# Transformer layer with gated linear attention, sparse attention and adaptive modulation

A Trainium2 kernel in Tile, and a series of changes to it. Each change is traced through the code, then its result is given.

The kernel runs one layer for a 1,024-token prompt and eight 8-token samples: modulation vectors, compressed cache keys and values, projections, gated linear attention, block-sparse attention and a feed-forward network. Most matmul operands are split on the Scalar and Vector engines (GpSimd in place of Vector for some feed-forward weights) into high and low parts, and `mm3` sums three products in PSUM banks taken by tag from pool `ps`. Weights stream through the `wr`, `wh` and `wl` slots of pool `wp`; `raw_unit` reuses the same seven slots for cache pages and for `w_ada` units. `ada_chunk` fills `self.ada` in twelve chunks, four in `first_phase` and eight between the steps of the generator `sample`. Semaphores and slot waits are generated from the recorded accesses to each tile.

## The inputs

The reference program's inputs, by name, type and shape:

~~~text
x_prompt: float32 [1, 1024, 1024]
x_sample: float32 [8, 8, 1024]
cache_kv: float32 [1, 160, 128, 4, 2, 64]
state_win: float32 [1, 8, 512, 2, 2, 64]
state_gla: float32 [1, 8, 4, 64, 128]
page_table: int32 [8, 16]
c_prompt: float32 [1, 1024]
c_sample: float32 [8, 1024]
norm_mix_pre: float32 [1, 1024]
norm_mix_post: float32 [1, 1024]
norm_ffn_pre: float32 [1, 1024]
norm_ffn_post: float32 [1, 1024]
w_ada: float32 [1, 1024, 6144]
b_ada: float32 [1, 6144]
w_in: float32 [1, 1024, 2856]
gla_w_gate: float32 [1, 16, 256]
gla_b_gate: float32 [1, 256]
gla_norm: float32 [1, 128]
cmp_pos: float32 [1, 2, 32, 64]
cmp_w1: float32 [1, 2, 32, 64, 256]
cmp_b1: float32 [1, 2, 256]
cmp_w2: float32 [1, 2, 256, 64]
cmp_b2: float32 [1, 2, 64]
w_out: float32 [1, 1024, 1024]
w_up: float32 [1, 1024, 4096]
w_down: float32 [1, 4096, 1024]
~~~

## The kernel

This version passes the check below. Parts that the changes do not touch are left out, as marked.

~~~python
from contextlib import ExitStack
from itertools import cycle, islice, product
import numpy as np
import concourse.bass as bass
import concourse.tile as tile
from concourse import mybir
F32 = mybir.dt.float32
F32R = mybir.dt.float32r
I32 = mybir.dt.int32
AF = mybir.ActivationFunctionType
OP = mybir.AluOpType
AX = mybir.AxisListType
D = 1024
NP = 1024
NS = 64
NT = NP + NS
EPS = 1e-6
BIG = 1e30
SLOPES = [2.0 ** -(h + 1) for h in range(8)]
CHUNKS = [(0, 384, 384), (384, 384, 384), (768, 256, 320)]
TILES = [(128 * i, 128) for i in range(8)] + [(NP, NS)]
SW, SS = (8, 7, 5, 4), (8, 7, 5, 4)
H2 = [(0, 256), (256, 128), (384, 128), (512, 256), (768, 320)]
SAMPLE_WORK = 10 + 4 * 28 + 8 * 3
STEPS = (SAMPLE_WORK, 16)
PARTS = [(0, 256, 256), (256, 256, 256), (512, 256, 256), (768, 256, 320)]
def total(part):
    return 2 * sum(8 * t + 8 + 128 * min(t + 1, 5) + 128 * (t + 1) for t in (range(6) if part < 3 else (6, 7)))
def shape_constants():
    c = {}
    p = np.arange(128)
    c["ident"] = np.eye(128, dtype=np.float32)
    r = np.arange(-896, 128)
    d = p[:, None] - r[None, :]
    big = {}
    big["m_sel"] = np.where(d >= 0, -d, -BIG).astype(np.float32)
    d = p[:, None] - np.arange(128)[None, :] + 512
    big["m_old"] = np.where(d <= 512, -d, -BIG).astype(np.float32)
    r = np.arange(-56, 8)
# ... lines 40 to 42 left out
    c["nslope"] = np.tile(-np.array(SLOPES, np.float32)[None, :], (128, 1))
# ... lines 44 to 63 left out
def sample_constants():
# ... lines 65 to 67 left out
    sl = np.array(SLOPES, np.float32)[kvh * 4 + g]
    row = np.arange(128)
    lt = (t[None, :] == row[:, None]).astype(np.float32)
    lt[8] = 1
    c["l_t"] = lt
# ... lines 73 to 97 left out
    c["blk"] = np.tile(np.where(np.arange(34) < 32, 64.0 * np.arange(34) - 2048, 0)[None, :], (128, 1)).astype(np.float32)
# ... lines 99 to 105 left out
    c["tri33"] = np.tile((s[None, :] < s[:, None]).astype(np.float32).reshape(1, -1), (128, 1))
    forced = np.zeros((1, 34), np.float32)
    forced[0, [0, 31, 32]] = 1
    c["nforced"] = np.tile(1 - forced, (128, 1))
    c["fscore"] = np.tile(1e4 * forced, (128, 1))
    st = np.arange(127) * 16
    bs = np.arange(33) * 64
    ov = np.minimum(st[:, None] + 32, bs[None, :] + 64) - np.maximum(st[:, None], bs[None, :])
    mm = np.zeros((128, 34), np.float32)
    mm[:127, :33] = np.clip(ov, 0, None) / 32
    c["m_map"] = mm
    first = ("l_t", "r_cmp", "r_slc", "r_win", "r_new", "oh_tok", "zero", "s_slope", "s_nslope", "spare")
    c["spare"] = c["zero"]
    return {**{k: c[k] for k in first}, **{k: v for k, v in c.items() if k not in first}}
def constants():
    c, big = shape_constants()
    f, at = {}, {}
    for n, d in (("cst", c), ("cst2", sample_constants()), ("cst3", big)):
        f[n], at[n] = pack(d)
    return f, at
def pack(c):
    at, off = {}, 0
    for k, v in c.items():
        at[k] = (off, v.shape[1])
        off += v.shape[1]
    return np.ascontiguousarray(np.concatenate(list(c.values()), 1)), at
FCOLS = [0, 128, 256, 384] + [1040 + 128 * i for i in range(4)] + [1552 + 128 * i for i in range(4)] \
    + [2064, 2192, 2320, 2576]
def layouts(i):
    f = {}
    x = np.concatenate([i["x_prompt"][0], i["x_sample"].reshape(NS, D)], 0)
    f["xT"] = x.T.reshape(8, 128, NT).transpose(1, 0, 2)
    c = np.concatenate([i["c_prompt"], i["c_sample"]], 0)
    f["cT"] = c.T.reshape(8, 128, 9).transpose(1, 0, 2)
    f["w_ada"] = i["w_ada"][0].reshape(2, 4, 128, 12, 2, 256).transpose(3, 4, 0, 2, 1, 5).reshape(12, 4, 128, 4, 256)
    f["b_ada"] = i["b_ada"].reshape(48, 128).T
    w = i["w_in"][0].reshape(8, 128, 2856).transpose(1, 0, 2)
    f["w_f"] = np.stack([w[:, :, a:a + 128] for a in FCOLS])
    f["w_za"] = np.concatenate([w[:, :, 1024:1040], w[:, :, 2816:2856]], 2)
    f["w_v"] = w[:, :, 512:1024].reshape(128, 2, 4, 2, 256).transpose(3, 1, 0, 2, 4)
    wt = np.concatenate([w[:, :, 2448:2576], w[:, :, 2704:2832]], 2)
    f["w_t"] = wt.reshape(128, 2, 4, 256).transpose(1, 0, 2, 3)
    f["wg"] = np.concatenate([i["gla_w_gate"][0], i["gla_b_gate"]], 0)
    f["w_out"] = i["w_out"][0].reshape(8, 128, 8, 128).transpose(2, 1, 0, 3)
    f["w_up"] = i["w_up"][0].reshape(8, 128, 32, 128).transpose(2, 1, 0, 3)
    f["w_down"] = i["w_down"][0].reshape(8, 4, 128, 4, 256).transpose(0, 3, 2, 1, 4)
    f["cw1"] = i["cmp_w1"][0].reshape(2, 4, 4, 128, 256).transpose(0, 1, 3, 2, 4)
    f["cb1"] = i["cmp_b1"].reshape(1, 2, 256)
    w2 = i["cmp_w2"][0].reshape(2, 2, 128, 64).transpose(2, 0, 1, 3)
    f["cw2"] = np.concatenate([w2, w2], 3)
    norms = [i[n].reshape(8, 128).T for n in ("norm_mix_pre", "norm_mix_post", "norm_ffn_pre", "norm_ffn_post")]
    b2 = i["cmp_b2"][0]
    f["small"] = np.concatenate(
        norms + [i["gla_norm"].reshape(128, 1), np.concatenate([b2[0], b2[0]])[:, None],
                 np.broadcast_to(np.concatenate([b2[1], b2[1]])[None], (128, 128)),
# ... lines 161 to 173 left out
OUTS = {
# ... lines 175 to 177 left out
def assemble(o):
    y = o["yT"].transpose(2, 1, 0).reshape(NT, D)
    rows = np.concatenate([o["okT"].transpose(2, 0, 1), o["ov"][:, None]], 1).reshape(NT, 4, 2, 64)
    win = np.stack([o["kwT"].T, o["vw"]], 1).reshape(NT, 2, 2, 64)
    ws = np.stack([o["wsk"].transpose(0, 2, 1), o["wsv"]], 2).reshape(1, 8, 512, 2, 2, 64)
    gp = o["gp"].reshape(2, 64, 2, 128).transpose(2, 0, 1, 3).reshape(1, 1, 4, 64, 128)
    gs = o["gs"].reshape(2, 64, 8, 2, 128).transpose(2, 3, 0, 1, 4).reshape(1, 8, 4, 64, 128)
    out = (y[None, :NP], y[NP:].reshape(8, 8, D), rows[None, None, :NP], rows[NP:].reshape(1, 8, 8, 4, 2, 64),
           win[None, None, NP - 512:NP], ws, gp, gs)
    return tuple(np.ascontiguousarray(v) for v in out)
class Prog:
    def __init__(self, nc, tc, a, at, dbg=None):
        self.nc, self.tc, self.a, self.at, self.dbg = nc, tc, a, at, dbg
        self.n = 0
        self.pages = {}
        self.slots = cycle(["wr", "wh", "wl", "wr", "wh", "wl", "wr"])
    def t(self, pool, shape, dt=F32, tag=None, bufs=None):
        self.n += 1
        kw = {} if bufs is None else {"bufs": bufs}
        return pool.tile(list(shape), dt, name=f"{tag}_{self.n}", tag=tag, **kw)
    def bank(self, tag):
        return self.t(self.ps, [128, 512], F32, tag, {"mm": 2, "dn": 2, "g": 3, "av": 1}[tag])
    def page_load(self, out, src, i, eng=None):
        eng = eng or self.nc.sync
        q = self.pages.setdefault(eng.engine, [])
        with ExitStack() as st:
            if len(q) >= 8:
                st.enter_context(self.tc.issue_after(q[-8].ins))
            v = eng.value_load(self.pt[0:1, i:i + 1], min_val=0, max_val=159)
        q.append(eng.dma_start(out, src[bass.ds(v, 1)].rearrange("o p n -> p (o n)")))
    def dump(self, name, ap):
        if self.dbg is not None and name in self.dbg:
            self.nc.sync.dma_start(self.dbg[name], ap)
    def split(self, h, l, src, lo=None):
        self.nc.scalar.copy(h, src)
        (lo or self.nc.vector).tensor_tensor(l, src, h.bitcast(F32), op=OP.subtract)
    def mm3(self, out, lhs, rhs, start, stop):
        (ah, al), (bh, bl) = lhs, rhs
        mm = self.nc.tensor.matmul
        mm(out, ah, bh, start=start, stop=False)
        mm(out, ah, bl, start=False, stop=False)
        mm(out, al, bh, start=False, stop=stop)
    def wunit(self, src, n, m, lo=None):
        r, h, l = (self.t(self.wp, [128, 1024], dt, tag, bufs)[:, :n * m].rearrange("p (n m) -> p n m", n=n)
                   for dt, tag, bufs in ((F32, "wr", 3), (F32R, "wh", 2), (F32R, "wl", 2)))
        self.nc.sync.dma_start(r, src)
        self.split(h, l, r, lo)
        return h, l
    def raw_unit(self):
        tag = next(self.slots)
        dt, bufs = (F32, 3) if tag == "wr" else (F32R, 2)
        x = self.t(self.wp, [128, 1024], dt, tag, bufs)
        return x if dt is F32 else x.bitcast(F32)
    def feat_linear(self, src, m, xs):
        h, l = self.wunit(src, 8, m)
        for x in xs:
            n = x[0].shape[2]
            ps = self.bank("mm")[:m, :n]
            for k in range(8):
                self.mm3(ps, (h[:, k, :], l[:, k, :]), (x[0][:, k], x[1][:, k]), k == 0, k == 7)
            yield ps
    def tok_linear(self, src, xs):
        units = [self.wunit(src[u], 4, 256) for u in range(2)]
        for c0, w in TILES:
            x, o = next((x, c0 - b) for x, (b, _, n) in zip(xs, CHUNKS) if b <= c0 < b + n)
            ps = self.bank("mm")[:w, :256]
            for k in range(8):
                h, l = units[k // 4]
                self.mm3(ps, (x[0][:, k, o:o + w], x[1][:, k, o:o + w]), (h[:, k % 4, :], l[:, k % 4, :]),
                         k == 0, k == 7)
            yield ps
    def run(self):
        nc, tc, a = self.nc, self.tc, self.a
        with ExitStack() as st:
            en = st.enter_context
            self.ps = en(tc.tile_pool(name="ps", bufs=1, space=bass.MemoryType.PSUM))
            cp = self.cp = en(tc.tile_pool(name="cp", bufs=1))
            self.wp = en(tc.tile_pool(name="wp", bufs=1))
            self.tags = {}
            self.pt = self.t(cp, [1, 128], I32, "pt")
            nc.sync.dma_start(self.pt, a["pt"])
            self.cst = self.t(cp, a["cst"].shape, F32, "cst")
            self.small = self.t(cp, a["small"].shape, F32, "small")
            self.mhalf = self.t(cp, [128, 16], F32, "mhalf")
            nc.gpsimd.memset(self.mhalf, -0.5)
            self.ada = self.t(cp, [128, 6, 8, 10], F32, "ada")
            self.cs = self.t(cp, [128, 8, 9], F32, "cs")
            self.bada = self.t(cp, [128, 48], F32, "bada")
            self.cmp_stack = ExitStack()
            cw = self.pool(self.cmp_stack, "cw", side="right")
            self.cw2h = self.t(cw, [128, 2, 2, 128], F32R, "cw2h")
            self.cw2l = self.t(cw, [128, 2, 2, 128], F32R, "cw2l")
            self.brow = self.t(cw, [3, 2, 256], F32, "brow")
            dr = en(tc.tile_pool(name="dr", bufs=1, space=bass.MemoryType.DRAM))
            self.kcs = self.t(dr, [8, 128, 128], F32, "kcs")
            self.vcs = self.t(dr, [8, 128, 128], F32, "vcs")
            self.x2d = self.t(dr, [128, 8, NT], F32, "x2d")
            self.h2d = {c0: [self.t(dr, [128, 8, w], F32R, f"h2d{c0}_{i}") for i in range(2)] for c0, w in H2}
            self.qns = self.t(cp, [128, 4, 64], F32, "qns")
            self.kn = [self.t(cp, [128, 64], F32, f"kn{b}") for b in range(2)]
            self.vn = [self.t(cp, [64, 128], F32, f"vn{b}") for b in range(2)]
            self.gates = self.t(cp, [128, 8, 24], F32, "gates")
            self.gates_s = self.t(cp, [64, 24], F32, "gates_s")
            self.qd = self.t(dr, [128, 4, NP], F32, "qd")
            self.kvd = self.t(dr, [4, 128, NT], F32, "kvd")
# ... lines 283 to 287 left out
    def C(self, name):
        o, n = self.at["cst"][name]
        return self.cst[:, o:o + n]
    def first_phase(self):
        nc, tc, a = self.nc, self.tc, self.a
        with ExitStack() as st:
# ... lines 294 to 299 left out
            def load_w1(kind):
                for u in range(4):
                    r = self.t(self.wp, [128, 1024], F32, "wr", 3).rearrange("p (n m) -> p n m", n=4)
                    nc.sync.dma_start(r, a["cw1"][kind, u])
                    self.split(w1h[:, kind, 4 * u:4 * u + 4], w1l[:, kind, 4 * u:4 * u + 4], r)
            def load_pages(b):
                raw = self.t(raws[1 - b % 2], [128, 16, 256], F32, "raw", 1)
                for g in range(16):
                    self.page_load(raw[:, g, :], a["cc"], b * 16 + g, nc.gpsimd if g % 2 else nc.sync)
                return raw
            load_w1(0)
            raw0 = load_pages(0)
            nc.sync.dma_start(self.small, a["small"])
            nc.sync.dma_start(self.cst, a["cst"])
            nc.sync.dma_start(self.brow[2:3], a["cb1"])
# ... lines 315 to 318 left out
            po = t([128, 2, 16, 2], "po", F32R)
            pos = self.small[:, 162:194].rearrange("p (k t) -> p k t", k=2)
            self.split(po[:, :, :, 0], po[:, :, :, 1], pos)
            bcol = t([128, 4, 2], "bcol")
            def hidden_bias(kind):
                ps = self.bank("dn")[:2, :256]
                for k in range(16):
                    nc.tensor.matmul(ps, po[:, kind, k, :], w1h[:, kind, k, :], start=k == 0, stop=False)
                    nc.tensor.matmul(ps, po[:, kind, k, :], w1l[:, kind, k, :], start=False, stop=k == 15)
                nc.vector.tensor_copy(self.brow[0:2, kind, :], ps)
                psb = self.bank("dn")[:, :4].rearrange("p (a b) -> p a b", a=2)
                for fh in range(2):
                    nc.tensor.matmul(psb[:, fh], self.brow[:, kind, fh * 128:(fh + 1) * 128],
                                     self.C("ones")[:3, :2], start=True, stop=True)
                nc.vector.tensor_copy(bcol[:, 2 * kind:2 * kind + 2], psb)
            cT = t([128, 8, 9], "cT")
            nc.sync.dma_start(cT, a["cT"])
            nc.scalar.activation(self.cs, cT, AF.Silu)
            nc.sync.dma_start(self.bada, a["b_ada"])
            def compress(b):
                raw = load_pages(b) if b else raw0
                for kind in range(2):
                    if b == 0:
                        hidden_bias(kind)
                    xh = t([128, 16, 130], "xh", F32R, 2)
                    xl = t([128, 16, 130], "xl", F32R, 2)
                    nc.vector.memset(xh[:, :, 128:130].bitcast(F32), 0.0)
                    nc.vector.memset(xl[:, :, 128:130].bitcast(F32), 0.0)
                    src = raw[:, :, kind * 128:(kind + 1) * 128].rearrange("p g (j c) -> p j g c", c=8)
                    self.split(xh[:, :, :128].rearrange("p j (g c) -> p j g c", c=8),
                               xl[:, :, :128].rearrange("p j (g c) -> p j g c", c=8), src)
                    hh = t([128, 2, 256], "hh", F32R, 1)
                    hl = t([128, 2, 256], "hl", F32R, 1)
                    for fh in range(2):
                        ps = self.bank("mm")[:, :256]
                        i = 0
                        for s in range(2):
                            for jp in range(8):
                                k = s * 8 + jp
                                f = slice(fh * 128, (fh + 1) * 128)
                                self.mm3(ps, (w1h[:, kind, k, f], w1l[:, kind, k, f]),
                                         (xh[:, 2 * jp:2 * jp + 2, s:s + 128], xl[:, 2 * jp:2 * jp + 2, s:s + 128]),
                                         k == 0, k == 15)
                        hid = t([128, 256], "hid", bufs=2)
                        nc.scalar.activation(hid, ps, AF.Silu, bias=bcol[:, kind * 2 + fh, 0:1])
                        nc.vector.tensor_copy(hh[:, fh], hid)
                        nc.vector.tensor_tensor(hl[:, fh], hid, hh[:, fh].bitcast(F32), op=OP.subtract)
                    if kind == 0:
                        ps = self.bank("g")[:, :256]
                        for fh in range(2):
                            self.mm3(ps, (self.cw2h[:, 0, fh], self.cw2l[:, 0, fh]), (hh[:, fh], hl[:, fh]),
                                     fh == 0, fh == 1)
                        kc = t([128, 128], "kc", bufs=2)
                        for h in range(2):
                            nc.vector.tensor_scalar(kc[h * 64:(h + 1) * 64], ps[h * 64:(h + 1) * 64, h * 128:(h + 1) * 128],
                                                    self.small[h * 64:(h + 1) * 64, 33:34], None, op0=OP.add)
                        nc.gpsimd.dma_start(self.kcs[b], kc)
                    else:
                        ps = self.bank("g")
                        for h in range(2):
                            for fh in range(2):
                                self.mm3(ps[:, h * 64:(h + 1) * 64],
                                         (hh[:, fh, h * 128:(h + 1) * 128], hl[:, fh, h * 128:(h + 1) * 128]),
                                         (self.cw2h[:, 1, fh, :64], self.cw2l[:, 1, fh, :64]), fh == 0, fh == 1)
                        vc = t([128, 128], "vc", bufs=2)
                        nc.vector.tensor_tensor(vc, ps[:, :128], self.small[:, 34:162], op=OP.add)
                        nc.gpsimd.dma_start(self.vcs[b], vc)
            for b in range(8):
                if 4 <= b < 7:
                    with ExitStack() as st2:
                        self.stats.append(self.pre_stats(self.pool(st2, "pre", side="right"), b - 4))
                if b == 7:
                    top.close()
                    self.hidden(0)
                    with ExitStack() as st2:
                        self.pre_norm(self.pool(st2, "pre", side="right"), 0, self.stats[0], 3)
                compress(b)
                for ch in range(2 * b, min(4, 2 * b + 2)):
                    self.ada_chunk(ch, "dn")
    def ada_chunk(self, ch, tag):
        nc, a = self.nc, self.a
        x = self.raw_unit()
        row, s = x[:, :512], x[:, 512:548].rearrange("p (k n) -> p k n", k=4)
        cs = x[:, 576:832].rearrange("p (k n) -> p k n", k=8)
        nc.gpsimd.memset(cs, 0.0)
        nc.gpsimd.tensor_copy(cs[:, :, :9], self.cs)
        ps = self.bank(tag)
        for u in range(4):
            w = self.raw_unit().rearrange("p (k n) -> p k n", k=4)
            nc.sync.dma_start(w, a["w_ada"][ch, u])
            f, kh = divmod(u, 2)
            for k in range(4):
                nc.tensor.matmul(ps[32 * k:32 * k + 32, 256 * f:256 * f + 256], cs[:, 4 * kh + k, :], w[:, k],
                                 start=kh == 0, stop=kh == 1)
        nc.vector.tensor_copy(row, ps)
        pe = self.bank(tag).rearrange("p (k j n) -> p k n j", k=4, j=4)
        for k in range(4):
            nc.tensor.transpose(pe[:, k].rearrange("p n j -> p j n"), row[:, 128 * k:128 * k + 128], self.C("ident"))
        kind, k0 = divmod(ch, 2)
        dst = self.ada[:, kind, 4 * k0:4 * k0 + 4, :9]
        nc.vector.tensor_reduce(s, pe[:, :, :9], axis=AX.X, op=OP.add)
        bias = self.bada[:, 4 * ch:4 * ch + 4, None].to_broadcast([128, 4, 9])
        g = {1: 0, 2: 8, 4: 16, 5: 24}.get(kind)
        if g is None:
            nc.vector.tensor_tensor(dst, s, bias, op=OP.add)
        else:
            gain = self.small[:, g + 4 * k0:g + 4 * k0 + 4, None].to_broadcast([128, 4, 9])
            nc.vector.tensor_tensor(s, s, bias, op=OP.add)
            nc.vector.scalar_tensor_tensor(dst, s, 1.0 if kind in (1, 4) else 0.0, gain, op0=OP.add, op1=OP.mult)
    def hidden(self, i):
        c0, npr, n = CHUNKS[i]
        hp = self.pool(self.right, f"hT{c0}", side="right")
        self.xs.append(tuple(self.t(hp, [128, 8, n], F32R, f"hT{k}") for k in range(2)))
    def sum_squares(self, pool, acc, pieces, bufs=2, tag="sq", eng=None):
        for k, p in enumerate(pieces):
            if k == 0:
                self.nc.scalar.activation(acc, p, AF.Square)
            else:
                sq = self.t(pool, [128, acc.shape[1]], F32, tag, bufs)
                self.nc.scalar.activation(sq, p, AF.Square)
                (eng or self.nc.vector).tensor_tensor(acc, acc, sq, op=OP.add)
    def rstd(self, pool, accs, n, count, tag="g"):
        r = self.t(pool, [128, len(accs) * -(-n // 128)], F32, "rs_r", 2)
        self.rstd_rows(pool, r, accs, n, count, tag)
        return self.rstd_spread(r, len(accs), n, tag)
    def rstd_rows(self, pool, r, accs, n, count, tag):
        nc = self.nc
        tiles = [(c, min(128, n - c)) for c in range(0, n, 128)]
        m = len(accs) * len(tiles)
        ss = self.bank(tag)[:, :2 * m].rearrange("p (m b) -> p m b", b=2)
# ... lines 449 to 454 left out
        full = n // 128
        for w, sel in ((128, slice(0, full)), (64, slice(full, None))):
            if w * (full < len(tiles) if w == 64 else full) == 0:
                continue
# ... lines 459 to 461 left out
    def rstd_spread(self, r, k, n, tag):
        tiles = [(c, min(128, n - c)) for c in range(0, n, 128)]
        ps = self.bank(tag)[:, :k * n]
        for i in range(k):
            for j, (c, w) in enumerate(tiles):
                x = i * len(tiles) + j
                self.nc.tensor.matmul(ps[:, n * i + c:n * i + c + w], r[:w, x:x + 1].to_broadcast([w, 128]),
                                      self.C("ident")[:w, :w], start=True, stop=True)
        return ps
    def scaled(self, out, x, r, k, npr, n, mul):
        nc, ada = self.nc, self.ada
        nc.vector.scalar_tensor_tensor(out[:, :npr], x[:, :npr], ada[:, mul, k, 0:1], r[:, :npr], op0=OP.mult, op1=OP.mult)
        if n > npr:
            nc.vector.tensor_tensor(out[:, npr:n], x[:, npr:n], r[:, npr:n], op=OP.mult)
            self.per_sequence(out, out, k, npr, n, mul, OP.mult)
    def per_sequence(self, out, x, k, npr, n, i, op):
        v = lambda y: y[:, npr:n].rearrange("p (b t) -> p b t", t=8)
        self.nc.vector.tensor_tensor(v(out), v(x), self.ada[:, i, k, 1:9, None].to_broadcast([128, 8, 8]), op=op)
    def normed(self, h, l, u, x, r, k, npr, n, mul, add):
        nc = self.nc
        self.scaled(u, x, r, k, npr, n, mul)
        b = self.ada[:, add, k, 0:1]
        nc.scalar.activation(h[:, :npr], u[:, :npr], AF.Identity, bias=b)
        nc.vector.scalar_tensor_tensor(l[:, :npr], u[:, :npr], b, h[:, :npr].bitcast(F32), op0=OP.add, op1=OP.subtract)
        if n > npr:
            self.per_sequence(u, u, k, npr, n, add, OP.add)
            self.split(h[:, npr:n], l[:, npr:n], u[:, npr:n])
    def pool(self, st, name, **kw):
        return st.enter_context(self.tc.tile_pool(name=name, bufs=1, reuse_waits="tile", **kw))
# ... lines 491 to 564 left out
    def ffn_inputs(self, pool, ci):
        c0, _, n = CHUNKS[ci]
        return self.t(pool, [128, 8, n], F32R, "fh"), self.t(pool, [128, 8, n], F32R, "fl")
    def ffn_loads(self, x, ci):
        c0, _, n = CHUNKS[ci]
        for o, w in H2:
            if c0 <= o < c0 + n:
                for y, d in zip(x, self.h2d[o]):
                    self.nc.sync.dma_start(y[:, :, o - c0:o - c0 + w].bitcast(F32), d.bitcast(F32))
    def load_x(self, pool, i, k, bufs):
        c0, npr, n = CHUNKS[i]
        xt = self.t(pool, [128, 384], F32, "xt", bufs)[:, :n]
        self.nc.sync.dma_start(xt, self.a["xT"][:, k, c0:c0 + n])
        return xt
    def pre_stats(self, pool, i):
        n = CHUNKS[i][2]
        acc = self.t(pool, [128, 384], F32, "acc", 1)[:, :n]
        self.sum_squares(pool, acc, (self.load_x(pool, i, k, 3) for k in range(8)))
        out = self.t(self.cp, [128, 3], F32, f"r{i}")
        self.rstd_rows(pool, out, [acc], n, D, "av")
        return out
    def pre_norm(self, pool, i, r, bufs):
        npr, n = CHUNKS[i][1:]
        r = self.rstd_spread(r, 1, n, "av")
        for k in range(8):
            xt = self.load_x(pool, i, k, bufs)
            u = self.t(pool, [128, 384], F32, "sq", 2)[:, :n]
            self.normed(self.xs[i][0][:, k], self.xs[i][1][:, k], u, xt, r, k, npr, n, 1, 0)
    def project_gla(self, pool, xs):
# ... lines 594 to 596 left out
        for cis in (slice(0, 1), slice(1, 3)):
            F = lambda i: zip(self.feat_linear(a["w_f"][i], 128, xs[cis]), CHUNKS[cis])
# ... lines 599 to 618 left out
    def project_gate(self, pool, xs):
        nc, a = self.nc, self.a
        for cis, i in product((slice(1, 3), slice(0, 1)), range(4)):
            for ps, (c0, npr, n) in zip(self.feat_linear(a["w_f"][4 + i], 128, xs[cis]), CHUNKS[cis]):
                e = self.t(pool, [128, 384], F32, "st", 2)[:, :n]
                nc.scalar.activation(e, ps, AF.Tanh, scale=0.5)
                nc.vector.scalar_tensor_tensor(e, e, 1.0, ps, op0=OP.add, op1=OP.mult)
                cat = self.catg[:, i, c0:c0 + n]
                nc.vector.scalar_tensor_tensor(cat, e, 0.5, cat, op0=OP.mult, op1=OP.mult)
                nc.gpsimd.dma_start(self.cgd[:, i, c0:c0 + n], cat)
    def project_q(self, pool, xs):
        nc, a = self.nc, self.a
        for i in range(4):
            for ps, (c0, npr, n) in zip(self.feat_linear(a["w_f"][8 + i], 128, xs), CHUNKS):
                s = self.t(pool, [128, 384], F32, "st", 2)[:, :n]
                nc.scalar.mul(s, ps, self.C("qscale")[:, i:i + 1])
                nc.gpsimd.dma_start(self.qd[:, i, c0:c0 + npr], s[:, :npr])
                if n > npr:
                    nc.vector.tensor_copy(self.qns[:, i], s[:, npr:])
    def project_kv(self, pool, xs):
        nc, a = self.nc, self.a
        F = lambda i: zip(self.feat_linear(a["w_f"][i], 128, xs), CHUNKS)
# ... lines 641 to 680 left out
    def gla(self, st):
# ... lines 682 to 692 left out
        for i in range(8):
# ... lines 694 to 702 left out
            B = t([128, 2, 138], "B")
# ... lines 704 to 712 left out
            E = t([128, 2, 9, 8], "E")
# ... lines 714 to 717 left out
            BE = t([128, 2, 9], "BE", 2)
# ... lines 719 to 733 left out
            for p in range(2):
                KI = t([128, 8, 8, 16], "KI", 2)
# ... lines 736 to 785 left out
    def gla_sample(self, pool):
# ... lines 787 to 809 left out
        QB = t([128, 2, 2, 64], "QB8")
# ... lines 811 to 818 left out
        A = t([64, 4, 64], "A8")
# ... lines 820 to 841 left out
        KT = t([128, 2, 128], "kt8", 1, F32R)
# ... lines 843 to 862 left out
    def keys_values(self, st):
# ... lines 864 to 869 left out
        with ExitStack() as st2:
# ... lines 871 to 873 left out
            M = 2 * nb
# ... lines 875 to 940 left out
    def gate(self, S, r, e):
        if e == 2:
            self.nc.scalar.mul(S, S, r)
        else:
            (self.nc.vector if e else self.nc.gpsimd).tensor_scalar(S, S, r, 0.0, op0=OP.mult, op1=OP.add)
    def attention(self, st):
# ... lines 947 to 952 left out
        def scores_pool(p):
            nonlocal sp
            sp = p
        m_sel, m_old, m_cmp = big[:, :1024], big[:, 1024:], self.C("m_cmp")
        def tile_attention(tt, c0):
            q32 = t([128, 4, 128], "q32", 2)
            nc.sync.dma_start(q32, self.qd[:, :, 128 * tt:128 * tt + 128])
            QS = t([128, 4, 2, 128], "QS", 2, F32R)
# ... lines 961 to 974 left out
            for kvh in range(2):
                av = self.bank("av")
                first = True
                for br, vb, k0, pieces in branches:
                    K = self.KC[:, kvh] if vb is None else self.KK[vb][:, kvh, :, k0:]
# ... lines 980 to 983 left out
                    S = [self.t(sp, [128, shape], F32, tag, bufs)[:, :width] for _ in range(4)]
# ... lines 985 to 1009 left out
                    for c in range(0, width, 128):
                        cw = min(128, width - c)
                        V = self.VC[:cw, kvh] if vb is None else self.VV[:, (k0 + c) // 128, vb, kvh]
# ... lines 1013 to 1028 left out
    def sample_select(self, keep, pool):
        nc = self.nc
        t = lambda shape, tag, bufs=1, dt=F32: self.t(pool, shape, dt, tag, bufs)
        C = self.C2
# ... lines 1033 to 1055 left out
        PC = self.PC = self.t(keep, [128, 4, 128], F32, "PC")
# ... lines 1057 to 1094 left out
    def load_tables(self, keep, t):
        nc, a = self.nc, self.a
        n = self.at["cst2"]["spare"][0] + 1
        self.cst2 = t(list(a["cst2"].shape), "cst2")
        nc.sync.dma_start(self.cst2, a["cst2"])
        self.cstr = self.t(keep, [128, n], F32R, "cstr")
        nc.vector.tensor_copy(self.cstr[:, :n - 4], self.cst2[:, :n - 4])
        self.cols = self.t(keep, [128, 4], F32, "cols")
        nc.vector.tensor_copy(self.cols, self.cst2[:, n - 4:n])
    def R2(self, name):
        o, n = self.at["cst2"][name]
        return self.cstr[:, o:o + n]
    def C2(self, name):
        o, n = self.at["cst2"][name]
        i = o - self.at["cst2"]["zero"][0]
        return self.cols[:, i:i + 1] if 0 <= i < 4 else self.cst2[:, o:o + n]
    def scores(self, ps, pr, keys, lt, rt):
        mm = self.nc.tensor.matmul
        mm(ps, lt, rt, start=True, stop=False)
        for b2 in range(2):
            mm(ps, self.Q[:, pr, b2], keys(b2), start=False, stop=b2 == 1)
    def softmax(self, S, mx, sm):
        nc = self.nc
        nc.vector.tensor_tensor(mx, mx, self.C2("s_nslope"), op=OP.mult)
        nc.scalar.activation(S, S, AF.Exp, scale=self.C2("s_slope"), bias=mx, accum_out=sm)
        nc.vector.tensor_scalar(sm, sm, 1e-30, None, op0=OP.max)
        nc.vector.reciprocal(sm, sm)
    def add_max(self, out, ps, tab, prev, mx):
        self.nc.vector.tensor_tensor_reduce(out=out, in0=ps, in1=tab, op0=OP.add, op1=OP.max, scale=1.0,
                                            scalar=-3e38 if prev is None else prev, accum_out=mx)
    def sample_attention(self, pool):
# ... lines 1126 to 1128 left out
        def unit():
            return t([128, 1024], "su", 2) if next(slots) else self.raw_unit()
        def load_pages(pr, q):
            us = []
            for b2 in range(2):
                u = unit().rearrange("p (g n) -> p g n", g=4)
                for g in range(4):
                    self.page_load(u[:, g], a["ckv"], (2 * pr + b2) * 16 + 4 * q + g, nc.gpsimd if g % 2 else nc.sync)
                us.append(u)
            return us
        def weigh(out, P, items, first, last):
            k = len(items)
            w = P.shape[1] // k
            pt = self.bank("mm")[:w, :128 * k]
            for g in range(k):
                nc.tensor.transpose(pt[:, 128 * g:128 * g + 128], P[:, w * g:w * g + w], self.C("ident"))
            PT = t([128, 512], "PT", 2)[:w, :128 * k]
            nc.scalar.copy(PT, pt)
            for g, v in enumerate(items):
                for o, x in v:
                    n = int(np.prod(x.shape[1:]))
                    nc.tensor.matmul(out[:, o:o + n], PT[:, 128 * g:128 * g + 128], x,
                                     start=first and g == 0, stop=last and g == k - 1 and x is v[-1][1])
        lt = self.R2("l_t")[:9]
        zero = C("zero")
        pair = lambda x: [(0, x[:, None, :].to_broadcast([64, 2, 128]))]
        for pr in range(4):
            mx, sm = t([128, 3], "mxs", 2), t([128, 2], "sms", 2)
# ... lines 1157 to 1165 left out
            W = t([128, 576], "Ws", 1)
            ps = self.bank("mm")
            self.scores(ps, pr, lambda b2: wk[:, b2], lt, self.R2("r_win")[:9])
            self.add_max(W[:, :512], ps, zero.to_broadcast([128, 512]), None, mx[:, 0:1])
            ps = self.bank("mm")[:, :64]
            self.scores(ps, pr, lambda b2: self.kn[1], *new)
            self.add_max(W[:, 512:], ps, zero.to_broadcast([128, 64]), mx[:, 0:1], mx[:, 2:3])
            yield 4
            self.softmax(W, mx[:, 2:3], sm[:, 1:2])
            nc.vector.tensor_tensor(sm[:, 1:2], sm[:, 1:2], self.G[:, pr, 2:3], op=OP.mult)
            nc.vector.tensor_scalar(W, W, sm[:, 1:2], None, op0=OP.mult)
            po = self.bank("mm").rearrange("p (a n) -> p a n", a=2)
            weigh(po[:, 1], self.PC[:, pr], [[(0, vc.rearrange("p b c -> p (b c)"))]], True, False)
            yield 1
            weigh(po[:, 1], W[:, :512], [[(0, wv[:, :, g])] for g in range(4)], False, False)
            weigh(po[:, 1], W[:, 512:], [pair(self.vn[1])], False, True)
            yield 2
            S = t([128, 2112], "Ss", 1)
            pen = self.pen[:, pr]
            for q in range(4):
                ps = self.bank("mm")
                self.scores(ps, pr, lambda b2: pages[q][b2][:, :, :128], lt,
                            self.R2("r_slc")[:9, None, :].to_broadcast([9, 8, 64]))
                self.add_max(S[:, 512 * q:512 * q + 512].rearrange("p (b i) -> p b i", i=64),
                             ps.rearrange("p (b i) -> p b i", i=64),
                             pen[:, 8 * q:8 * q + 8, None].to_broadcast([128, 8, 64]),
                             mx[:, 0:1] if q else None, mx[:, 0:1])
                yield 2
            ps = self.bank("mm")[:, :64]
            self.scores(ps, pr, lambda b2: self.kn[0], *new)
            self.add_max(S[:, 2048:], ps, pen[:, 32:33].to_broadcast([128, 64]), mx[:, 0:1], mx[:, 1:2])
            self.softmax(S, mx[:, 1:2], sm[:, 0:1])
            nc.vector.tensor_tensor(sm[:, 0:1], sm[:, 0:1], self.G[:, pr, 1:2], op=OP.mult)
            yield 3
            weigh(po[:, 0], S[:, 2048:], [pair(self.vn[0])], True, False)
            for q in range(4):
                items = [[(128 * b2, pages[q][b2][:, g, 128:]) for b2 in range(2)] for g in range(4)]
                weigh(po[:, 0], S[:, 512 * q:512 * q + 512], items, False, q == 3)
                yield 2
            O = t([128, 64], "O", 1)
            for b2 in range(2):
                for h in range(2):
                    s = slice(64 * b2 + 32 * h, 64 * b2 + 32 * h + 32)
                    c = slice(128 * b2 + 64 * h, 128 * b2 + 64 * h + 64)
                    nc.vector.tensor_scalar(O[s], po[s, 0, c], sm[s, 0:1], None, op0=OP.mult)
                    nc.vector.tensor_tensor(O[s], O[s], po[s, 1, c], op=OP.add)
            pt = self.bank("mm")[:64, :128]
            nc.tensor.transpose(pt, O, self.C("ident"))
            for par in range(2):
                for b2 in range(2):
                    src = pt.rearrange("p (b h g r t) -> p b r (h g) t", b=2, h=2, g=2, r=2)[:, b2, par]
                    c = (2 * pr + b2) * 8
                    nc.scalar.copy(self.cats[64 * par:64 * par + 64, :, c:c + 8], src)
            yield 1
    def sample(self):
        chunks, done = iter(range(4, 12)), 0
        for step in self.sample_steps():
            done += step
            yield step
            if done >= 12:
                done = 0
                for ch in islice(chunks, 1):
                    self.ada_chunk(ch, "g")
                    yield 3
        for ch in chunks:
            self.ada_chunk(ch, "g")
            yield 3
    def sample_steps(self):
        keep_stack = ExitStack()
        keep = self.pool(keep_stack, "keep", side="right")
        with ExitStack() as st:
            yield from self.sample_select(keep, self.pool(st, "sel", side="right"))
        with ExitStack() as st:
            yield from self.sample_attention(self.pool(st, "sat", side="right"))
        keep_stack.close()
    def wout_inputs(self, pool, catn, tok0, npr, n):
        t = lambda shape, tag, bufs=1, dt=F32: self.t(pool, shape, dt, tag, bufs)
        bufs = 2 if tok0 < 512 else 1
        x = t([128, 8, n], "cth", bufs, F32R), t([128, 8, n], "ctl", bufs, F32R)
        for k in range(8):
            if k < 4:
                cg = t([128, n], "xt", 2)
                self.nc.sync.dma_start(cg, self.cgd[:, k, tok0:tok0 + n])
# ... lines 1249 to 1254 left out
    def wout(self, xs, x2s):
        for d in range(8):
            for ps, x2 in zip(self.feat_linear(self.a["w_out"][d], 128, xs), x2s):
                self.nc.scalar.copy(x2[:, d], ps)
                yield 1
    def wout_norms(self, pool, bank, x2, tok0, npr, n):
        nc, a = self.nc, self.a
# ... lines 1262 to 1283 left out
    def ffn(self, st, x):
# ... lines 1285 to 1292 left out
        t = lambda shape, tag, bufs=1, dt=F32: self.t(pool, shape, dt, tag, bufs)
        def up(ch, cis):
            out = {ci: [] for ci in cis}
            for f in range(4):
                w = self.wunit(a["w_up"][4 * ch + f], 8, 128, nc.gpsimd if cis == (0,) and f % 2 else None)
                for ci in cis:
                    n = CHUNKS[ci][2]
                    ps = self.bank("mm")[:, :n]
                    for k in range(8):
                        self.mm3(ps, (w[0][:, k], w[1][:, k]), (x[ci][0][:, k], x[ci][1][:, k]), k == 0, k == 7)
# ... lines 1303 to 1308 left out
            return out
        def down(ch, d2, hids):
            w = self.wunit(a["w_down"][ch, d2], 4, 256, nc.gpsimd if 0 in hids and len(hids) == 1 and ch < 2 and d2 % 2 else None)
            for dd in range(2):
                d = 2 * d2 + dd
                m = slice(128 * dd, 128 * dd + 128)
                for ci, hl in hids.items():
                    c0, npr, n = CHUNKS[ci]
                    ps = self.bank("dn")[:, :n]
                    for f in range(4):
                        self.mm3(ps, (w[0][:, f, m], w[1][:, f, m]), hl[f], f == 0, f == 3)
                    o = fo[ci][:, d]
                    if ch == 0:
                        nc.scalar.copy(o, ps)
                    else:
# ... lines 1324 to 1354 left out
INS = ["cst", "small", "pt", "xT", "cT", "w_ada", "b_ada", "w_f", "w_za", "w_v", "w_t", "wg", "w_out", "w_up",
       "w_down", "cw1", "cb1", "cw2", "cc", "ckv", "swk", "swv", "sg", "cst2", "cst3"]
def kernel(**inputs):
# ... lines 1358 to 1364 left out
    for n in INS:
        a[n] = nc.dram_tensor(n, arrays[n].shape, mybir.dt.from_np(arrays[n].dtype), kind="ExternalInput").ap()
    for n, shape in OUTS.items():
        a[n] = nc.dram_tensor(n, shape, F32, kind="ExternalOutput").ap()
# ... lines 1369 to 1372 left out
TC = {"schedule_with_timeline_sim": True}
~~~

## The check

Each version is built for the chip and then run in the instruction-level simulator with its race detector on. The run must end, and the outputs must be finite and agree with the reference within bounds. A version can fail by a data race (a PSUM bank conflict among them), a semaphore race, a deadlock, NaN or inf, wrong values, a read of memory that it has not written, or a refusal by the build. The simulator fills memory that was never written with NaN and refuses most reads of bytes that still belong to an earlier tile. Tile gives a tile its slot at its first write; tiles of one tag take their slots in the order in which the code first writes them, while other ready work may be reordered; a deadlock over slots is found when the kernel is built.

## Change 1, to the kernel above

~~~diff
--- before.py
+++ after.py
@@ -137,7 +137,7 @@
     f["xT"] = x.T.reshape(8, 128, NT).transpose(1, 0, 2)
     c = np.concatenate([i["c_prompt"], i["c_sample"]], 0)
     f["cT"] = c.T.reshape(8, 128, 9).transpose(1, 0, 2)
-    f["w_ada"] = i["w_ada"][0].reshape(2, 4, 128, 12, 2, 256).transpose(3, 4, 0, 2, 1, 5).reshape(12, 4, 128, 4, 256)
+    f["w_ada"] = i["w_ada"][0].reshape(2, 4, 128, 12, 2, 256).transpose(3, 0, 4, 2, 1, 5).reshape(12, 4, 128, 4, 256)
     f["b_ada"] = i["b_ada"].reshape(48, 128).T
     w = i["w_in"][0].reshape(8, 128, 2856).transpose(1, 0, 2)
     f["w_f"] = np.stack([w[:, :, a:a + 128] for a in FCOLS])
@@ -406,7 +406,7 @@
         for u in range(4):
             w = self.raw_unit().rearrange("p (k n) -> p k n", k=4)
             nc.sync.dma_start(w, a["w_ada"][ch, u])
-            f, kh = divmod(u, 2)
+            kh, f = divmod(u, 2)
             for k in range(4):
                 nc.tensor.matmul(ps[32 * k:32 * k + 32, 256 * f:256 * f + 256], cs[:, 4 * kh + k, :], w[:, k],
                                  start=kh == 0, stop=kh == 1)
@@ -1225,10 +1225,10 @@
             if done >= 12:
                 done = 0
                 for ch in islice(chunks, 1):
-                    self.ada_chunk(ch, "g")
+                    self.ada_chunk(ch, "mm")
                     yield 3
         for ch in chunks:
-            self.ada_chunk(ch, "g")
+            self.ada_chunk(ch, "mm")
             yield 3
     def sample_steps(self):
         keep_stack = ExitStack()
~~~

The change reorders the `w_ada` units so that `kh` is the outer index and `f` the inner one, and moves the later `ada_chunk` calls from tag `"g"` to `"mm"`. Two things are to be checked: whether each half's `kh == 0` product in `ps` is still added to by its `kh == 1` matmul, and whether the two `"mm"` slots suffice while `sample_attention` holds `po`.

With `kh, f = divmod(u, 2)`, unit 0 starts columns 0 to 255 of each `ps` quadrant and unit 1 starts columns 256 to 511 of the same bank. The Trainium skill's page "PSUM — Partial Sum Buffer" says that a start clears the written bits of the whole bank on that quadrant, so unit 2 overwrites the first half's sum. That fault needs a finished instruction order; slots are granted while the order is made, so the next fault is met first.

`pages[q][b2]` keeps eight units live until the value `weigh` calls. At most two fit in `su`, so at least six of the seven `raw_unit` slots are held. From `yield 4` to the third score yield are 4 + 1 + 2 + 6 = 13 steps, so `done >= 12` emits a chunk before any page is weighed.

The chunk's first matmul needs two `raw_unit` slots, for `cs` and `w`; at most one is free, so `ps` stays unwritten. The pair's next `"mm"` tiles come later in the code and wait behind `ps`. The pages are freed only through those tiles, which closes the circle.

Verdict: it deadlocks.

Result: the version deadlocked.

~~~text
DeadlockException: Deadlock detected!
Tile wh_1011_8678 (needed by I-8679, InstDMACopy from kernel.py::408) is waiting for a slot of tag 'wh' of pool 'wp' (bufs=2); all of that tag's slots are held by wh_965_8259, wh_969_8423.
Tile wl_1012_8684 (needed by I-8685, InstDMACopy from kernel.py::408) is waiting for a slot of tag 'wl' of pool 'wp' (bufs=2); all of that tag's slots are held by wl_966_8300, wl_970_8464.
Tile vc_1167_9297 (needed by I-9298, InstDMACopy from kernel.py::1159) is waiting for a slot of tag 'vc' of pool 'sat' (bufs=1); all of that tag's slots are held by vc_961_8212.
Tile su_1168_9299 (needed by I-9301, InstDMACopy from kernel.py::1161) is waiting for a slot of tag 'su' of pool 'sat' (bufs=2); all of that tag's slots are held by su_963_8215, su_967_8341.
[cut]
~~~

## Change 2, to the kernel above

~~~diff
--- before.py
+++ after.py
@@ -1,5 +1,5 @@
 from contextlib import ExitStack
-from itertools import cycle, islice, product
+from itertools import cycle, product
 import numpy as np
 import concourse.bass as bass
 import concourse.tile as tile
@@ -21,7 +21,7 @@
 TILES = [(128 * i, 128) for i in range(8)] + [(NP, NS)]
 SW, SS = (8, 7, 5, 4), (8, 7, 5, 4)
 H2 = [(0, 256), (256, 128), (384, 128), (512, 256), (768, 320)]
-SAMPLE_WORK = 10 + 4 * 28 + 8 * 3
+SAMPLE_WORK = 10 + 4 * 28
 STEPS = (SAMPLE_WORK, 16)
 PARTS = [(0, 256, 256), (256, 256, 256), (512, 256, 256), (768, 256, 320)]
 def total(part):
@@ -137,7 +137,7 @@
     f["xT"] = x.T.reshape(8, 128, NT).transpose(1, 0, 2)
     c = np.concatenate([i["c_prompt"], i["c_sample"]], 0)
     f["cT"] = c.T.reshape(8, 128, 9).transpose(1, 0, 2)
-    f["w_ada"] = i["w_ada"][0].reshape(2, 4, 128, 12, 2, 256).transpose(3, 4, 0, 2, 1, 5).reshape(12, 4, 128, 4, 256)
+    f["w_ada"] = i["w_ada"][0].reshape(4, 2, 128, 12, 512).transpose(3, 0, 2, 1, 4)
     f["b_ada"] = i["b_ada"].reshape(48, 128).T
     w = i["w_in"][0].reshape(8, 128, 2856).transpose(1, 0, 2)
     f["w_f"] = np.stack([w[:, :, a:a + 128] for a in FCOLS])
@@ -261,8 +261,6 @@
             self.mhalf = self.t(cp, [128, 16], F32, "mhalf")
             nc.gpsimd.memset(self.mhalf, -0.5)
             self.ada = self.t(cp, [128, 6, 8, 10], F32, "ada")
-            self.cs = self.t(cp, [128, 8, 9], F32, "cs")
-            self.bada = self.t(cp, [128, 48], F32, "bada")
             self.cmp_stack = ExitStack()
             cw = self.pool(self.cmp_stack, "cw", side="right")
             self.cw2h = self.t(cw, [128, 2, 2, 128], F32R, "cw2h")
@@ -333,8 +331,39 @@
                 nc.vector.tensor_copy(bcol[:, 2 * kind:2 * kind + 2], psb)
             cT = t([128, 8, 9], "cT")
             nc.sync.dma_start(cT, a["cT"])
-            nc.scalar.activation(self.cs, cT, AF.Silu)
-            nc.sync.dma_start(self.bada, a["b_ada"])
+            cs = t([128, 8, 32], "cs")
+            nc.vector.memset(cs, 0.0)
+            nc.scalar.activation(cs[:, :, :9], cT, AF.Silu)
+            bada = t([128, 48], "bada")
+            nc.sync.dma_start(bada, a["b_ada"])
+            def ada_chunk(ch):
+                ps = self.bank("dn")
+                ws = []
+                for u in range(4):
+                    w = self.raw_unit().rearrange("p (k n) -> p k n", k=2)
+                    nc.sync.dma_start(w, a["w_ada"][ch, u])
+                    ws += [w[:, 0], w[:, 1]]
+                for k in (6, 7, 4, 5, 2, 3, 0, 1):
+                    j = slice(32 * (k % 4), 32 * (k % 4) + 32)
+                    nc.tensor.matmul(ps[j], cs[:, k, :], ws[k], start=k >= 4, stop=k < 4)
+                row = t([128, 512], "arow", bufs=2)
+                nc.vector.tensor_copy(row, ps)
+                pe = self.bank("dn").rearrange("p (k j n) -> p k n j", k=4, j=4)
+                for k in range(4):
+                    nc.tensor.transpose(pe[:, k].rearrange("p n j -> p j n"), row[:, 128 * k:128 * k + 128], self.C("ident"))
+                kind, k0 = divmod(ch, 2)
+                dst = self.ada[:, kind, 4 * k0:4 * k0 + 4, :9]
+                s = t([128, 4, 9], "asum", bufs=2)
+                nc.vector.tensor_reduce(s, pe[:, :, :9], axis=AX.X, op=OP.add)
+                bias = bada[:, 4 * ch:4 * ch + 4, None].to_broadcast([128, 4, 9])
+                g = {1: 0, 2: 8, 4: 16, 5: 24}.get(kind)
+                if g is None:
+                    nc.vector.tensor_tensor(dst, s, bias, op=OP.add)
+                else:
+                    gain = self.small[:, g + 4 * k0:g + 4 * k0 + 4, None].to_broadcast([128, 4, 9])
+                    nc.vector.tensor_tensor(s, s, bias, op=OP.add)
+                    nc.vector.scalar_tensor_tensor(dst, s, 1.0 if kind in (1, 4) else 0.0, gain,
+                                                   op0=OP.add, op1=OP.mult)
             def compress(b):
                 raw = load_pages(b) if b else raw0
                 for kind in range(2):
@@ -393,38 +422,8 @@
                     with ExitStack() as st2:
                         self.pre_norm(self.pool(st2, "pre", side="right"), 0, self.stats[0], 3)
                 compress(b)
-                for ch in range(2 * b, min(4, 2 * b + 2)):
-                    self.ada_chunk(ch, "dn")
-    def ada_chunk(self, ch, tag):
-        nc, a = self.nc, self.a
-        x = self.raw_unit()
-        row, s = x[:, :512], x[:, 512:548].rearrange("p (k n) -> p k n", k=4)
-        cs = x[:, 576:832].rearrange("p (k n) -> p k n", k=8)
-        nc.gpsimd.memset(cs, 0.0)
-        nc.gpsimd.tensor_copy(cs[:, :, :9], self.cs)
-        ps = self.bank(tag)
-        for u in range(4):
-            w = self.raw_unit().rearrange("p (k n) -> p k n", k=4)
-            nc.sync.dma_start(w, a["w_ada"][ch, u])
-            f, kh = divmod(u, 2)
-            for k in range(4):
-                nc.tensor.matmul(ps[32 * k:32 * k + 32, 256 * f:256 * f + 256], cs[:, 4 * kh + k, :], w[:, k],
-                                 start=kh == 0, stop=kh == 1)
-        nc.vector.tensor_copy(row, ps)
-        pe = self.bank(tag).rearrange("p (k j n) -> p k n j", k=4, j=4)
-        for k in range(4):
-            nc.tensor.transpose(pe[:, k].rearrange("p n j -> p j n"), row[:, 128 * k:128 * k + 128], self.C("ident"))
-        kind, k0 = divmod(ch, 2)
-        dst = self.ada[:, kind, 4 * k0:4 * k0 + 4, :9]
-        nc.vector.tensor_reduce(s, pe[:, :, :9], axis=AX.X, op=OP.add)
-        bias = self.bada[:, 4 * ch:4 * ch + 4, None].to_broadcast([128, 4, 9])
-        g = {1: 0, 2: 8, 4: 16, 5: 24}.get(kind)
-        if g is None:
-            nc.vector.tensor_tensor(dst, s, bias, op=OP.add)
-        else:
-            gain = self.small[:, g + 4 * k0:g + 4 * k0 + 4, None].to_broadcast([128, 4, 9])
-            nc.vector.tensor_tensor(s, s, bias, op=OP.add)
-            nc.vector.scalar_tensor_tensor(dst, s, 1.0 if kind in (1, 4) else 0.0, gain, op0=OP.add, op1=OP.mult)
+                for ch in range(2 * b, min(12, 2 * b + 2)):
+                    ada_chunk(ch)
     def hidden(self, i):
         c0, npr, n = CHUNKS[i]
         hp = self.pool(self.right, f"hT{c0}", side="right")
@@ -1218,19 +1217,6 @@
                     nc.scalar.copy(self.cats[64 * par:64 * par + 64, :, c:c + 8], src)
             yield 1
     def sample(self):
-        chunks, done = iter(range(4, 12)), 0
-        for step in self.sample_steps():
-            done += step
-            yield step
-            if done >= 12:
-                done = 0
-                for ch in islice(chunks, 1):
-                    self.ada_chunk(ch, "g")
-                    yield 3
-        for ch in chunks:
-            self.ada_chunk(ch, "g")
-            yield 3
-    def sample_steps(self):
         keep_stack = ExitStack()
         keep = self.pool(keep_stack, "keep", side="right")
         with ExitStack() as st:
~~~

The change computes all twelve modulation chunks inside the `compress` loop, with a new `w_ada` layout, a local `ada_chunk` that loads four units before its matmuls, and a smaller `SAMPLE_WORK`. Two things are to be checked: whether `ws[k]` pairs with `cs[:, k, :]` and each quadrant of `ps` starts and stops its sum once, and whether the `raw_unit` slots can hold all four units together.

The host array is now `(12, 4, 128, 2, 512)`: unit `u` carries weight rows 256u to 256u + 255 as two blocks. `ws += [w[:, 0], w[:, 1]]` makes `ws[k]` rows 128k to 128k + 127 over 512 columns, the block that `cs[:, k, :]` holds of `cT`. In the order `(6, 7, 4, 5, 2, 3, 0, 1)` the quadrants are 2, 3, 0, 1 with `start=k >= 4`, then 2, 3, 0, 1 with `stop=k < 4`. Each starts and stops once, and the Trainium skill's page "PSUM — Partial Sum Buffer" confines a start's clearing to the quadrants written.

`raw_unit` cycles `wr`, `wh`, `wl`, `wr`, `wh`, `wl`, `wr`. Any four consecutive entries, the wrap included, ask for at most two of one tag, against 3, 2 and 2 slots. Besides the units, the matmuls that free them need only `cs` and a `"dn"` bank, and `ps` and `pe` fit its two slots.

`range(2 * b, min(12, 2 * b + 2))` reaches chunk 11 at `b == 5`, so all six kinds of `self.ada` are written. `SAMPLE_WORK` drops the 24 steps that left `sample`.

Verdict: it passes the check.

Result: the version passed the check.

## Change 3, on top of change 2

~~~diff
--- before.py
+++ after.py
@@ -137,7 +137,7 @@
     f["xT"] = x.T.reshape(8, 128, NT).transpose(1, 0, 2)
     c = np.concatenate([i["c_prompt"], i["c_sample"]], 0)
     f["cT"] = c.T.reshape(8, 128, 9).transpose(1, 0, 2)
-    f["w_ada"] = i["w_ada"][0].reshape(4, 2, 128, 12, 512).transpose(3, 0, 2, 1, 4)
+    f["w_ada"] = i["w_ada"][0].reshape(2, 4, 128, 12, 2, 256).transpose(3, 4, 0, 2, 1, 5).reshape(12, 4, 128, 4, 256)
     f["b_ada"] = i["b_ada"].reshape(48, 128).T
     w = i["w_in"][0].reshape(8, 128, 2856).transpose(1, 0, 2)
     f["w_f"] = np.stack([w[:, :, a:a + 128] for a in FCOLS])
~~~

The change has the host lay out `w_ada` as `(12, 4, 128, 4, 256)`, with the column half as the outer unit index, and leaves the kernel code alone. Two things are to be checked: whether the DMA source `a["w_ada"][ch, u]` has the shape of its destination `w`, and whether `ws[k]` holds the 128 weight rows that `cs[:, k, :]` multiplies, across all 512 columns.

The array is now `(12, 4, 128, 4, 256)`, so `a["w_ada"][ch, u]` is `[128, 4, 256]`, while the destination `w` is a `[128, 2, 512]` view. On both sides a partition is one run of 1,024 floats, so the copy moves the right number of bytes in order and every element of `w` is written.

The transpose makes unit `u` equal to 2f + kh, where `f` is the column half and `kh` the row half. A partition of unit 0 holds row blocks 0, 1, 2, 3, each with columns 0 to 255 only. The view therefore gives `ws[0]` block 0 followed by block 1, and `ws[1]` block 2 followed by block 3, where one block across 512 columns is wanted. For columns 256 to 511 `cs[:, 0, :]` multiplies block 1's weights of columns 0 to 255, and `cs[:, 1, :]` never meets block 1.

Of the sixteen half blocks, only the first half of `ws[0]` and the second half of `ws[7]` are in place. All chunks are affected, and `pre_norm` scales and shifts every token by the resulting `self.ada`, so the projections and everything after them are wrong though finite.

Verdict: it gives wrong values.

Result: the version gave wrong values.

~~~text
output 0 (1, 1024, 1024): relative error 8.836e-01 (under 2e-2 is asked for); farthest at (0, 587, 125): -0.05324447154998779 for 11.626161575317383
output 1 (8, 8, 1024): relative error 8.811e-01 (under 2e-2 is asked for); farthest at (0, 6, 494): 1.2081172466278076 for -6.32447624206543
output 2 (1, 1, 1024, 4, 2, 64): relative error 7.926e-01 (under 2e-2 is asked for); farthest at (0, 0, 758, 0, 1, 52): -1.9809743165969849 for 3.0136289596557617
output 3 (1, 8, 8, 4, 2, 64): relative error 8.253e-01 (under 2e-2 is asked for); farthest at (0, 3, 6, 1, 1, 17): 2.218233108520508 for -2.643770694732666
output 4 (1, 1, 512, 2, 2, 64): relative error 8.064e-01 (under 2e-2 is asked for); farthest at (0, 0, 30, 0, 0, 7): -1.8124001026153564 for 2.798002243041992
[cut]
~~~

## Change 4, to the kernel above

~~~diff
--- before.py
+++ after.py
@@ -137,7 +137,7 @@
     f["xT"] = x.T.reshape(8, 128, NT).transpose(1, 0, 2)
     c = np.concatenate([i["c_prompt"], i["c_sample"]], 0)
     f["cT"] = c.T.reshape(8, 128, 9).transpose(1, 0, 2)
-    f["w_ada"] = i["w_ada"][0].reshape(2, 4, 128, 12, 2, 256).transpose(3, 4, 0, 2, 1, 5).reshape(12, 4, 128, 4, 256)
+    f["w_ada"] = i["w_ada"][0].reshape(4, 2, 128, 12, 512).transpose(3, 0, 2, 1, 4)
     f["b_ada"] = i["b_ada"].reshape(48, 128).T
     w = i["w_in"][0].reshape(8, 128, 2856).transpose(1, 0, 2)
     f["w_f"] = np.stack([w[:, :, a:a + 128] for a in FCOLS])
~~~

The change has the host lay out `w_ada` as `(12, 4, 128, 2, 512)`, two row blocks of 512 columns per unit, and leaves the kernel code alone. Two things are to be checked: whether `a["w_ada"][ch, u]` has the shape of the tile view `w` it is loaded into, and whether `w[:, k]` holds the rows and columns that `divmod(u, 2)` assigns to it.

The array becomes `(12, 4, 128, 2, 512)`, so `a["w_ada"][ch, u]` is `[128, 2, 512]`, while `w` is `self.raw_unit().rearrange("p (k n) -> p k n", k=4)`, a `[128, 4, 256]` view. Each partition is a run of 1,024 floats on both sides, so the copy fills the tile completely and in order.

The matmul takes `w[:, k]` as row block 4kh + k, columns 256f to 256f + 255, with `f, kh = divmod(u, 2)`. Unit `u` now holds blocks 2u and 2u + 1 with all 512 columns. So `w[:, 0]` and `w[:, 1]` are the two column halves of block 2u, and `w[:, 2]` and `w[:, 3]` those of block 2u + 1. In unit 0, `cs[:, 1, :]` multiplies block 0 and `cs[:, 2, :]` multiplies block 1. Unit 1 should hold blocks 4 to 7 and holds 2 and 3.

Of sixteen pairings, only `w[:, 0]` of unit 0 and `w[:, 3]` of unit 3 match. The starts and stops in `ps` are untouched, so the sums are finite, but every chunk of `self.ada` is wrong and so is all that it modulates.

Verdict: it gives wrong values.

Result: the version gave wrong values.

~~~text
output 0 (1, 1024, 1024): relative error 8.653e-01 (under 2e-2 is asked for); farthest at (0, 593, 552): 5.007169723510742 for -6.513416767120361
output 1 (8, 8, 1024): relative error 8.816e-01 (under 2e-2 is asked for); farthest at (3, 7, 287): 4.320158958435059 for -3.7503819465637207
output 2 (1, 1, 1024, 4, 2, 64): relative error 7.961e-01 (under 2e-2 is asked for); farthest at (0, 0, 65, 1, 0, 40): -2.582118272781372 for 2.3156790733337402
output 3 (1, 8, 8, 4, 2, 64): relative error 8.059e-01 (under 2e-2 is asked for); farthest at (0, 4, 2, 2, 0, 29): 0.8818843960762024 for -3.6178503036499023
output 4 (1, 1, 512, 2, 2, 64): relative error 8.105e-01 (under 2e-2 is asked for); farthest at (0, 0, 404, 0, 0, 35): -1.8780615329742432 for 2.9175074100494385
[cut]
~~~
